# Two-layer decoder mixing recurrent heads, with dense and expert feed-forward layers

A Trainium2 kernel in raw Bass, and a series of changes to it. Each change is traced through the code, then its result is given.

Activations stay in `X`, with features on partitions and 288 tokens on the free dimension, while weight panels are loaded into slots of `UP` and counted by `full[s]`. In each layer the tensor engine projects 14 panels into `PS` banks 0 to 3, and the scalar and vector engines copy each panel's two banks into `proj`, counted by `ev_a` and `ev_d`. `mix` then runs the recurrent and attention-like heads, four output panels are added to `X` scaled by `ALPHA`, and a layer norm follows. Layer 0 ends with a dense gated feed-forward block, and layer 1 ends with eight experts whose down projections are added into `YE` under `moe_y`. Ordering between engines comes from explicit semaphores: each wait names a running count, with `A_IN`, `D_IN`, `D_OUT`, `D_UP` and `D_DOWN` as the counts at which the phases begin.

## The inputs

The reference program's inputs, by name, type and shape:

~~~text
x_prompt: float32 [1, 256, 1024]
x_sample: float32 [8, 4, 1024]
state_rglru_h: float32 [2, 8, 256]
state_rglru_conv: float32 [2, 8, 3, 256]
state_mlstm_C: float32 [2, 8, 4, 64, 64]
state_mlstm_n: float32 [2, 8, 4, 64]
state_mlstm_m: float32 [2, 8, 4]
state_ret_S: float32 [2, 8, 4, 64, 64]
state_hgrn_S: float32 [2, 8, 4, 64, 64]
w_in: float32 [2, 1024, 3592]
w_out: float32 [2, 1024, 1024]
ln_mix_g: float32 [2, 1024]
ln_mix_b: float32 [2, 1024]
ln_ffn_g: float32 [2, 1024]
ln_ffn_b: float32 [2, 1024]
conv_w: float32 [2, 4, 256]
conv_b: float32 [2, 256]
lru_wr: float32 [2, 4, 64, 64]
lru_br: float32 [2, 256]
lru_wi: float32 [2, 4, 64, 64]
lru_bi: float32 [2, 256]
lru_lambda: float32 [2, 256]
mlstm_bi: float32 [2, 4]
mlstm_bf: float32 [2, 4]
mlstm_norm_g: float32 [2, 256]
ret_norm_g: float32 [2, 256]
hgrn_lb: float32 [2, 256]
hgrn_norm_g: float32 [2, 256]
ffn_w1: float32 [1, 1024, 2816]
ffn_w3: float32 [1, 1024, 2816]
ffn_w2: float32 [1, 2816, 1024]
moe_router: float32 [1, 1024, 8]
moe_router_b: float32 [1, 8]
moe_w1: float32 [1, 8, 1024, 1408]
moe_w3: float32 [1, 8, 1024, 1408]
moe_w2: float32 [1, 8, 1408, 1024]
~~~

## The kernel

This version passes the check below. Parts that the changes do not touch are left out, as marked.

~~~python
from contextlib import ExitStack
from types import SimpleNamespace
import numpy as np
import concourse.bass as bass
from concourse import mybir
F32 = mybir.dt.float32
U32 = mybir.dt.uint32
ALU = mybir.AluOpType
ACT = mybir.ActivationFunctionType
AX_X = mybir.AxisListType.X
P = 128
D, KT = 1024, 8
SEQ, NB, DSEQ = 256, 8, 4
NS = NB * DSEQ
T = SEQ + NS
DEPTH, GW, NH, HD = 2, 256, 4, 64
PAST = 2048
D_FF, NE, D_FE = 2816, 8, 1408
FT_E = D_FE // P
GATE_COL = 2 * GW + 4 * GW
NPT = 28
XA, GA, QB, KB, VB, OB, QC, KC, VC, GC, QD, FD, ID, GD = range(0, NPT, 2)
ALPHA = (2.0 * DEPTH) ** 0.25
LN_EPS, HEAD_EPS = 1e-5, 1e-6
TINY = 2.0 ** -60
WP = 3 + SEQ + NB * (3 + DSEQ)
WC = WP - 3
SC = 3 + SEQ
WS = SEQ + P + NS
LEVELS = (64, 32, 16, 8, 4, 2, 1)
NEG = -1e30
U_IN, U_OUT = (0, 33), (14, 47)
U_UP, U_DOWN, U_MOE = 18, 29, 51
U_EXP = FT_E + KT
UP_SLOTS = ((6, 7), (0, 1))
DOWN_SLOTS = ((2, 3, 4), (8, 9, 10))
E_SLOTS = (0, 1, 6, 7, 8, 9, 10, 2, 3, 4, 5)
LOADS_MOE = (19, 19, 4, 4, 4, 2, 6, 6, 2, 2, 2) + (0,) * 6
LOADS_L1 = (12, 12, 3, 3, 3, 1, 6, 6, 2, 2, 2)
A_IN = (1, 15)
D_IN, D_OUT = (1, 34), (15, 48)
D_UP, D_DOWN = 19, 30
N_INPUTS = 13 + 3 + 3
STORES = 3 * 3 + 2 + 6
VEC = {}
for _name, _rows in (("ln_mix_g", 16), ("ln_mix_b", 16), ("ln_ffn_g", 16), ("ln_ffn_b", 16), ("conv_w", 16),
                     ("conv_b", 4), ("lru_br", 4), ("lru_bi", 4), ("lru_lambda", 4), ("mlstm_norm_g", 4),
                     ("ret_norm_g", 4), ("hgrn_norm_g", 4), ("hgrn_lb", 4)):
    VEC[_name] = (sum(r for _, r in VEC.values()), _rows)
NVEC = sum(r for _, r in VEC.values())
def shape_tables():
    parts, where, at = [], {}, 0
    def put(name, a):
        nonlocal at
        a = np.asarray(a, np.float32)
        full = np.zeros((P,) + a.shape[1:], np.float32)
        full[:a.shape[0]] = a
        flat = full.reshape(P, -1)
        where[name] = (at, a.shape[0], a.shape[1:])
        parts.append(flat)
        at += flat.shape[1]
    r = np.arange(P)
    put("ident", np.eye(P))
# ... lines 64 to 67 left out
    pos = np.concatenate([np.arange(SEQ), PAST + np.tile(np.arange(DSEQ), NB)]).astype(np.float32)
# ... lines 69 to 106 left out
def decoder_kernel(nc, A, out, tab, where):
    with ExitStack() as ctx:
        def sb(name, shape):
            return ctx.enter_context(nc.sbuf_tensor(name, shape, F32))
        sems = {}
        class Sems:
            def get(self, name):
                if name not in sems:
                    sems[name] = ctx.enter_context(nc.semaphore(name))
                return sems[name]
            __getattr__ = get
        S = Sems()
        UP = sb("up_slots", [P, 11, 2048])
        OV = sb("overlay", [P, 11264])
        TB = sb("tables", [P, tab.shape[1]])
        X = sb("x", [P, KT, T])[:, :, :]
        VE = sb("vectors", [P, NVEC])
        STC = sb("state_cols", [P, 160])
        OUTC = sb("out_cols", [P, 96])
        MB = sb("mix_or_moe", [P, 8576])
        WG = sb("gate_weights", [P, KT, 8])
        LW = sb("lru_weights", [P, 2, 2, P])
        GB = sb("mlstm_gate_bias", [NH, 2, DEPTH])
        M0 = sb("mlstm_m", [NH, DEPTH, NB])
        M1 = sb("mlstm_m_new", [NH, 1 + NB])
        SM = sb("small", [P, 640])
        LC = sb("layer_consts", [P, 16])
        RW = sb("router", [P, KT, NE])
        RB = sb("router_bias", [P, NE])
        PS = ctx.enter_context(nc.psum_tensor("ps", [P, 8, 512], F32))
        def tb(name):
            at, rows, shape = where[name]
            n = int(np.prod(shape))
            a = TB[0:rows, at:at + n]
            if len(shape) == 2:
                a = a.rearrange("p (a b) -> p a b", a=shape[0])
            return a
        def cut(buf, at, *shape):
            a = buf[:, at:at + int(np.prod(shape))]
            if len(shape) == 2:
                a = a.rearrange("p (a b) -> p a b", a=shape[0])
            if len(shape) == 3:
                a = a.rearrange("p (a b c) -> p a b c", a=shape[0], b=shape[1])
            if len(shape) == 4:
                a = a.rearrange("p (a b c d) -> p a b c d", a=shape[0], b=shape[1], c=shape[2])
            return a
# ... lines 153 to 156 left out
        ROWS = OV[0:NH, (NPT + KT) * T:11264]
        hid = cut(OV, 0, 22, T)
        sil = cut(OV, 22 * T, 4, T)
        SQ = cut(OV, 0, KT, T)
        RSTD = cut(OV, KT * T, 1, T)[:, 0]
        SDEV = cut(OV, KT * T + T, 1, T)[:, 0]
# ... lines 163 to 168 left out
        R = [scr[:, 640 * i:640 * i + 640] for i in range(9)]
        VT = cut(MB, 0, 3, 6 * P)
        KTK = cut(MB, 2304, 2, 3, 2 * P)
        S0 = cut(MB, 3840, 3, 2 * NB * HD)
        WT = cut(MB, 6912, NH, WS)
        hid_e = cut(MB, 0, FT_E, T)
        sil_e = cut(MB, 3168, 2, T)
        YE = cut(MB, 3744, KT, T)
        GBC = cut(MB, 6048, NE, T)
        vec = {name: VE[:, at:at + n] for name, (at, n) in VEC.items()}
        def slot(s):
            return UP[:, s, :].rearrange("p (k n) -> p k n", k=8)
# ... lines 181 to 189 left out
        PFIN = sb("prompt_states", [P, 3, 2, HD])
        OROW = sb("out_rows", [96, P])
        QH = sb("sample_queries", [P, 2, 2, NS])
        GE = sb("end_decay", [P, 2, 1 + NB])
# ... lines 194 to 203 left out
        C2 = [R[i][:, 0:2 * T].rearrange("p (a t) -> p a t", a=2) for i in range(9)]
        rotmp = MB[:, 6912:6912 + 4 * T].rearrange("p (a t) -> p a t", a=4)
        Vm = scr[0:NS, 0:4 * NB * HD].rearrange("p (h b v) -> p h b v", h=NH, b=NB)
        E = scr[:, 3840:3840 + NH * WS].rearrange("p (h w) -> p h w", h=NH)
        embc = R[4][:, 0:640].rearrange("p (a w) -> p a w", a=2)
        TH = scr[:, 2560:2560 + 6 * T].rearrange("p (a t) -> p a t", a=6)
        AT = WT.rearrange("p h w -> p (h w)")[:, 0:1024].rearrange("p (c h i) -> p c h i", c=2, h=NH)
        ATs = WT.rearrange("p h w -> p (h w)")[0:NS, 1024:1024 + NH * NS].rearrange("p (h i) -> p h i", h=NH)
        Y = proj[:, QC:QC + 6]
        Y_RET, Y_ML, Y_HG = 0, 2, 4
        SQ6 = proj[:, QB:QB + 6]
        SD6 = proj[:, QD:QD + 6]
        NL = len(LEVELS) + 1
        LG, PR, EQ, TM, SEL, PX = (SM[:, 24 * i:24 * i + 24].rearrange("p (t e) -> p t e", t=3) for i in range(6))
        T3 = [SM[:, 144 + 3 * i:147 + 3 * i] for i in range(6)]
        GTOK = SM[:, 168:192].rearrange("p (t e) -> p t e", t=3)
        GROW = SM[0:NE, 200:200 + T]
        block = ctx.enter_context(nc.Block())
        def level_view(x, s):
            w = SEQ if s >= DSEQ else T
            b = x[:, :, 0:w].rearrange("p a (n h s) -> p a n h s", h=2, s=s)
            return b[:, :, :, 0], b[:, :, :, 1]
        def state_view(ap, l, b0, nb):
            return ap[l, b0:b0 + nb].rearrange("b (p h) d v -> (h d) p b v", h=2)
        def s0(kind):
            return S0[:, kind].rearrange("p (a b v) -> p a b v", a=2, b=NB)
        @block.sync
        def _(sp):
            sp.dma_start(TB[:, :], tab).then_inc(S.tables_in, 16)
            for name, (at, n) in VEC.items():
                src = A[name]
                src = src.rearrange("l c (w p) -> (l c w) p", p=P) if len(src.shape) == 3 else \
                    src.rearrange("l (w p) -> (l w) p", p=P)
                sp.dma_start(vrows[at:at + n, :], src).then_inc(S.inputs_in, 16)
            sp.dma_start(srows[0:96, :], A["state_rglru_conv"].rearrange("l b c (w p) -> (l b c w) p", p=P)
                         ).then_inc(S.inputs_in, 16)
# ... lines 240 to 247 left out
            def refill(s, dst, src):
                sp.dma_start(dst, src).then_inc(full[s], 16)
            def in_panel(l, u, h):
                skip = 8 if isinstance(u, int) and u >= 6 else 0
                refill(h, slot(h), w_in[l][:, :, u * 256 + skip:u * 256 + skip + 256])
# ... lines 253 to 270 left out
                    def up_panel(h, c):
                        for s, w in zip(UP_SLOTS[h], (f_w1, f_w3)):
                            refill(s, slot(s), w[0][:, :, c])
# ... lines 274 to 361 left out
                def store(dst, src, **kw):
                    pool.dma_start(dst, src, **kw).then_inc(S.states_stored, 16)
# ... lines 364 to 382 left out
        def _(pe):
            def mm(o, lhsT, rhs, start=True, stop=True):
                return pe.matmul(o, lhsT, rhs, start=start, stop=stop)
            def tr(o, src, k):
                return pe.transpose(o, src, ident[0:k, 0:k])
# ... lines 388 to 398 left out
            def layer_norm(q, src, summed, count):
                pe.wait_ge(summed, count)
                for k in range(KT):
                    last = mm(PS[:, 6, 0:T], tb("lnmean"), src[:, k], k == 0, k == KT - 1)
                last.then_inc(S.ln_mean_ps, 1)
                for k in range(KT):
                    if k % 4 == 0:
                        pe.wait_ge(S.ln_sq, 2 * q + k // 4 + 1)
                    last = mm(PS[:, 7, 0:T], tb("lnmean"), SQ[:, k], k == 0, k == KT - 1)
                last.then_inc(S.ln_var_ps, 1)
            def tile_out(bank, w, nk, rhs, k0=0, kend=None):
                kend = nk if kend is None else kend
                for k in range(nk):
                    last = mm(PS[:, bank, 0:T], w(k), rhs[:, k0 + k], k0 + k == 0, k0 + k == kend - 1)
                return last
            def mix(l):
# ... lines 415 to 418 left out
                last.then_inc(S.g_ps, 1)
                pe.wait_ge(S.ev_a, A_IN[l] + 14)
                pe.wait_ge(S.ev_d, D_IN[l] + 14)
                for t in range(3):
                    n = P if t < 2 else NS
# ... lines 424 to 441 left out
                def rows_of(h):
                    return HD * (h % 2), h // 2
                def scores(q, k, ready):
                    for h in range(NH):
                        r, p = rows_of(h)
                        kk, qq = proj[r:r + HD, k + p], proj[r:r + HD, q + p]
                        mm(PS[:, h, 0:SEQ], kk[:, 0:P], qq[:, 0:SEQ])
                        mm(PS[:, h, SEQ:SEQ + P], kk[:, P:SEQ], qq[:, P:SEQ])
                        last = mm(PS[0:NS, h, SEQ + P:WS], kk[:, SEQ:T], qq[:, SEQ:T])
                    last.then_inc(ready, 1)
                def keys(src, ready):
                    for t in range(3):
                        n = P if t < 2 else NS
                        for p in range(2):
                            at = (t % 2) * 256 + p * P
                            last = tr(PS[0:n, 6 + t // 2, at:at + P], src(p)[:, t * P:t * P + n], P)
                    last.then_inc(ready, 1)
                def outputs(bank, kind, v, carry):
                    for h in range(NH):
                        r, p = rows_of(h)
                        o = PS[r:r + HD, bank + p]
                        mm(o[:, 0:SEQ], v(0, h), WT[:, h, 0:SEQ], True, False)
                        mm(o[:, P:SEQ], v(1, h), WT[:, h, SEQ:SEQ + P], False, True)
                        mm(o[:, SEQ:T], v(2, h), WT[0:NS, h, SEQ + P:WS], True, False)
                        for b in range(NB):
                            c = slice(DSEQ * b, DSEQ * b + DSEQ)
                            last = mm(o[:, SEQ + DSEQ * b:SEQ + DSEQ * b + DSEQ], carry(r, p, b),
                                      QH[r:r + HD, kind, p, c], False, b == NB - 1)
                    return last
                def value(kind):
                    return lambda t, h: VT[0:(P if t < 2 else NS), t, kind * 256 + h * HD:kind * 256 + h * HD + HD]
                def key(buf, t, h):
                    return KTK[0:(P if t < 2 else NS), buf, t, h * HD:h * HD + HD]
                def sample_states(buf, bank):
                    for h in range(NH):
                        r, p = rows_of(h)
                        last = mm(PS[r:r + HD, bank + p, :], key(buf, 2, h), Vm[:, h].rearrange("p b v -> p (b v)"))
                    return last
# ... lines 480 to 527 left out
                    for c, n, rhs in ((p * HD, HD, lambda t: value(0)(t, h)), (P + p, 1, lambda t: onesc[:, 0:1])):
                        o = PS[r:r + HD, 6, c:c + n]
                        mm(o, key(0, 0, h), rhs(0), True, False)
                        mm(o, key(0, 1, h), rhs(1), False, True)
                    mm(PS[r:r + HD, 6, P + 8 + 8 * p:P + 16 + 8 * p], key(0, 2, h), tb("batchmask"))
                pe.wait_ge(S.vm_m, done)
                sample_states(0, 2).then_inc(S.mst_ps, 1)
                pe.wait_ge(S.my_done, done)
                pe.wait_ge(S.mst_done, done)
                for e in range(NL):
                    lo = 2 * (e % 2)
                    pe.wait_ge(S.hl_ready, (NL - 1) * l + min(e + 1, NL - 1))
                    if e >= 2:
                        pe.wait_ge(S.hl_done, NL * l + e - 1)
                    qq, kk = (C2[lo], C2[lo + 1]) if e < NL - 1 else (C2[5], C2[4])
                    for h in range(NH):
                        r, p = rows_of(h)
                        for c in range(2):
                            last = mm(PS[:, lo + h % 2, (2 * c + p) * P:(2 * c + p) * P + P],
                                      kk[r:r + HD, p, c * P:c * P + P], qq[r:r + HD, p, c * P:c * P + P])
                        if e >= NL - 3:
                            last = mm(PS[0:NS, 4 + lo + h % 2, p * NS:p * NS + NS], kk[r:r + HD, p, SEQ:T],
                                      qq[r:r + HD, p, SEQ:T])
                    last.then_inc(S.hl_ps, 1)
                pe.wait_ge(S.hk_ready, done)
                keys(lambda p: C2[8][:, p], S.hk_ps)
                pe.wait_ge(S.hk_done, done)
                for c in range(2):
                    for h in range(NH):
                        r, p = rows_of(h)
                        last = mm(PS[r:r + HD, 6 + c, p * HD:p * HD + HD], key(0, c, h), value(2)(c, h))
                    last.then_inc(S.hc_ps, 1)
                pe.wait_ge(S.hl_done, NL * done)
                pe.wait_ge(S.hc_done, done)
                for h in range(NH):
                    r, p = rows_of(h)
                    o = PS[r:r + HD, 4 + p]
                    mm(o[:, 0:P], value(2)(0, h), AT[:, 0, h])
                    mm(o[:, P:SEQ], value(2)(1, h), AT[:, 1, h], True, False)
                    mm(o[:, P:SEQ], SC0[r:r + HD, p], C2[7][r:r + HD, p, P:SEQ], False, True)
                    mm(o[:, SEQ:T], value(2)(2, h), ATs[:, h], True, False)
                    for b in range(NB):
                        c = slice(SEQ + DSEQ * b, SEQ + DSEQ * b + DSEQ)
# ... lines 571 to 586 left out
            for l in range(DEPTH):
                pe.wait_ge(S.ev_a, A_IN[l])
                pe.wait_ge(S.ev_d, D_IN[l])
                if l:
                    pe.wait_ge(S.x_ready_a, 2 * l)
                    pe.wait_ge(S.x_ready_d, 2 * l)
                with pe.Fori(0, 7) as i:
                    for h in range(2):
                        pe.wait_ge(full[h], i * 16 + 16 * ((LOADS_L1[h] if l else 0) + 1))
                        pe.wait_ge(S.ev_a, i * 2 + (A_IN[l] + h - 1))
                        pe.wait_ge(S.ev_d, i * 2 + (D_IN[l] + h - 1))
                        for b in range(2):
                            last = tile_out(2 * h + b, lambda k: slot(h)[:, k, b * P:b * P + P], KT, X)
# ... lines 600 to 602 left out
                for u in range(4):
                    s = 2 + u
                    pe.wait_ge(full[s], 16 * ((LOADS_L1[s] if l else 0) + 1))
                    if u >= 2:
                        pe.wait_ge(S.ev_d, D_OUT[l] + u - 1)
                    for b in range(2):
                        last = tile_out(2 * (u % 2) + b, lambda k: slot(s)[:, k, b * P:b * P + P], KT, mixed)
                    last.then_inc(S.ps, 1)
                pe.wait_ge(S.orow_done, l + 1)
                layer_norm(2 * l, X, S.ev_d, D_OUT[l] + 4)
                pe.wait_ge(S.x_ready_a, 2 * l + 1)
                pe.wait_ge(S.x_ready_d, 2 * l + 1)
                if l == 0:
                    def up(n, h):
                        for j, s in enumerate(UP_SLOTS[h]):
                            pe.wait_ge(full[s], n * 8 + (16 * ((0, 7)[h] + 1) - 8 * h))
                            for b in range(2):
                                last = tile_out(4 * h + 2 * j + b, lambda k: slot(s)[:, k, b * P:b * P + P], KT, X)
                        last.then_inc(S.ps, 1)
                    pe.wait_ge(S.ev_d, D_UP)
                    with pe.Fori(0, 5) as i:
                        for h in range(2):
                            pe.wait_ge(S.ev_d, i * 2 + (D_UP + h - 1))
                            up(i * 2 + h, h)
                    pe.wait_ge(S.ev_d, D_UP + 9)
                    up(10, 0)
                    pe.wait_ge(S.ev_d, D_UP + 11)
                    for m in range(4):
                        if m >= 2:
                            pe.wait_ge(S.ev_d, D_DOWN + m - 1)
                        for j, s in enumerate(DOWN_SLOTS[m % 2]):
                            before = (1, 0)[m % 2] + m // 2
# ... lines 635 to 639 left out
                        last.then_inc(S.ps, 1)
                    layer_norm(1, X, S.ev_d, D_DOWN + 4)
            pe.wait_ge(S.small_in, 16 * 5)
            for t in range(3):
# ... lines 644 to 648 left out
            for t in range(3):
                n = P if t < 2 else NS
                last = tr(PS[0:NE, 1, t * P:t * P + n], GTOK[0:n, t], n)
            last.then_inc(S.gt_ps, 1)
            pe.wait_ge(S.gt_done, 1)
            for e in range(NE):
                mm(PS[:, e, 0:T], ident[0:NE, e:e + 1].to_broadcast([NE, P]), GROW).then_inc(S.gbc_ps, 1)
            pe.wait_ge(S.gbc_done, 1)
            with pe.Fori(0, NE) as e:
                for ft in range(FT_E):
                    s = E_SLOTS[ft]
                    pe.wait_ge(full[s], e * 32 + (16 * LOADS_MOE[s] + 32))
                    if ft >= 2:
                        pe.wait_ge(S.moe_h, e * FT_E + (ft - 1))
                    for b in range(2):
                        last = tile_out(2 * (ft % 2) + b, lambda k: slot(s)[:, k, b * P:b * P + P], KT, X)
                    last.then_inc(S.ps, 1)
                pe.wait_ge(S.moe_h, e * FT_E + FT_E)
                for j in range(6):
                    pe.wait_ge(full[11 + j], e * 16 + 16)
                for m in range(KT):
                    pe.wait_ge(S.moe_y, e * KT + max(m - 1, 0))
                    tile_out(4 + m % 2, lambda k: W2[:, k, m * P:m * P + P], FT_E, hid_e).then_inc(S.ps, 1)
            layer_norm(3, YE, S.moe_y, NE * KT)
            pe.wait_ge(S.x_ready_a, 4)
            pe.wait_ge(S.x_ready_d, 4)
            for t in range(3):
                n = P if t < 2 else NS
                for k in range(KT):
                    last = tr(PS[0:n, 2 * t + k // 4, (k % 4) * P:(k % 4) * P + P], X[:, k, t * P:t * P + n], P)
            last.then_inc(S.y_ps, 1)
        @block.scalar
        def _(act):
            def f(o, i, fn, **kw):
                return act.activation(o, i, fn, **kw)
            act.wait_ge(S.x_ps, 1)
            f(X[:, 4:8, 0:P], PS[:, 3, :].rearrange("p (k t) -> p k t", k=4), ACT.Copy)
            f(X[:, 4:8, P:SEQ], PS[:, 5, :].rearrange("p (k t) -> p k t", k=4), ACT.Copy)
            f(X[:, 4:8, SEQ:T], PS[:, 7, :].rearrange("p (k t) -> p k t", k=4)[:, :, 0:NS], ACT.Copy
              ).then_inc(S.ev_a, 1)
            act.wait_ge(S.prep_e, 1)
            f(N0S[:, 0:4], N0S[:, 0:4], ACT.Exp).then_inc(S.prep_exp, 1)
            act.wait_ge(S.prep_s, 1)
            f(N0S[:, 40:44], N0S[:, 40:44], ACT.Exp).then_inc(S.prep_exp, 1)
            def layer_norm(q, l, g, b):
                for h in range(2):
                    act.wait_ge(S.ln_xc, 2 * q + h + 1)
                    f(SQ[:, 4 * h:4 * h + 4], X[:, 4 * h:4 * h + 4], ACT.Square).then_inc(S.ln_sq, 1)
                act.wait_ge(S.ln_var_ps, q + 1)
                f(SDEV, PS[:, 7, 0:T], ACT.Sqrt, bias=LN_EPS).then_inc(S.ln_sd, 1)
                act.wait_ge(S.ln_xn, q + 1)
                for k in range(4):
                    last = f(X[:, k], X[:, k], ACT.Identity, scale=vec[g][:, KT * l + k:KT * l + k + 1],
                             bias=vec[b][:, KT * l + k:KT * l + k + 1])
                last.then_inc(S.x_ready_a, 1)
            def mix(l):
                done = l + 1
                act.wait_ge(S.v_ps, done)
                for t in range(3):
                    n = P if t < 2 else NS
                    for i in range(2):
# ... lines 710 to 770 left out
            for l in range(DEPTH):
                with act.Fori(0, 7) as i:
                    for h in range(2):
                        act.wait_ge(S.ps, i * 2 + (U_IN[l] + h + 1))
                        f(proj[:, bass.ds(i * 4 + 2 * h, 1), :], PS[:, 2 * h:2 * h + 1, 0:T], ACT.Copy
                          ).then_inc(S.ev_a, 1)
                act.wait_ge(S.ev_a, A_IN[l] + 14)
                act.wait_ge(S.ev_d, D_IN[l] + 14)
                mix(l)
                layer_norm(2 * l, l, "ln_mix_g", "ln_mix_b")
                if l == 0:
                    def up(n, h):
                        act.wait_ge(S.ps, n + (U_UP + 1))
                        act.wait_ge(S.ev_d, n + (D_UP - 1))
                        f(sil[:, 2 * h:2 * h + 2], PS[:, 4 * h:4 * h + 2, 0:T], ACT.Silu).then_inc(S.sl, 1)
                    with act.Fori(0, 5) as i:
# ... lines 787 to 807 left out
                n = P if t < 2 else NS
                last = f(xtok[0:n, t, 0:512], PS[0:n, 2 * t, :], ACT.Copy)
            last.then_inc(S.y_rows_a, 1)
        @block.vector
        def _(v):
            chain = [0]
            def link(ins):
                chain[0] += 1
                ins.then_inc(S.dve_chain, 1)
                v.wait_ge(S.dve_chain, chain[0])
            def sig(ins, s, n):
                ins.then_inc(s, 1)
                v.wait_ge(s, n)
            tt, ts, stt, cp = v.tensor_tensor, v.tensor_scalar, v.scalar_tensor_tensor, v.tensor_copy
            M, AD, SU, MX, MN = ALU.mult, ALU.add, ALU.subtract, ALU.max, ALU.min
            v.wait_ge(S.cols_ps, 1)
            cp(VE[:, :], PS[:, 0, 0:NVEC])
            link(cp(STC[:, :], PS[:, 1, 0:160]))
            v.wait_ge(S.x_ps, 1)
            cp(X[:, 0:4, 0:P], PS[:, 2, :].rearrange("p (k t) -> p k t", k=4))
            cp(X[:, 0:4, P:SEQ], PS[:, 4, :].rearrange("p (k t) -> p k t", k=4))
            cp(X[:, 0:4, SEQ:T], PS[:, 6, :].rearrange("p (k t) -> p k t", k=4)[:, :, 0:NS]).then_inc(S.ev_d, 1)
            lam = vec["lru_lambda"]
            e_, z, y2, pl, t0 = (N0S[:, 4 * i:4 * i + 4] for i in range(5))
            hlb = vec["hgrn_lb"]
            mx2, d2 = N0S[:, 24:26], N0S[:, 40:44]
            link(stt(t0, lam, -1.0, lam, M, MX))
            sig(ts(e_, t0, -1.0, None, M), S.prep_e, 1)
            link(tt(mx2, hlb[:, 0:2], hlb[:, 2:4], MX))
            tt(d2[:, 0:2], hlb[:, 0:2], mx2, SU)
            sig(tt(d2[:, 2:4], hlb[:, 2:4], mx2, SU), S.prep_s, 1)
            v.wait_ge(S.prep_exp, 2)
            link(ts(t0, e_, 2.0, None, AD))
            link(v.reciprocal(t0, t0))
            link(tt(z, e_, t0, M))
            link(tt(y2, z, z, M))
            link(ts(pl, y2, 1.0 / 19, 1.0 / 17, M, AD))
            for n in (15, 13, 11, 9, 7, 5, 3, 1):
                link(tt(pl, pl, y2, M))
                link(ts(pl, pl, 1.0 / n, None, AD))
            link(tt(pl, pl, z, M))
            link(ts(t0, lam, -1.0, 0.0, M, MX))
            link(stt(t0, pl, 2.0, t0, M, AD))
# ... lines 851 to 865 left out
            def layer_norm(q, l, src, g, b):
                v.wait_ge(S.ln_mean_ps, q + 1)
                for h in range(2):
                    k = slice(4 * h, 4 * h + 4)
                    sig(tt(X[:, k], src[:, k], PS[:, 6, 0:T].unsqueeze(1).to_broadcast([P, 4, T]), SU),
                        S.ln_xc, 2 * q + h + 1)
                v.wait_ge(S.ln_sd, q + 1)
                link(v.reciprocal(RSTD, SDEV))
                rb4 = RSTD.unsqueeze(1).to_broadcast([P, 4, T])
                tt(X[:, 0:4], X[:, 0:4], rb4, M).then_inc(S.ln_xn, 1)
                link(tt(X[:, 4:8], X[:, 4:8], rb4, M))
                for k in range(4, 8):
                    last = ts(X[:, k], X[:, k], vec[g][:, KT * l + k:KT * l + k + 1],
                              vec[b][:, KT * l + k:KT * l + k + 1], M, AD)
                last.then_inc(S.x_ready_d, 1)
            def mix(l):
# ... lines 882 to 886 left out
                v.memset(xpad[:, :, 0:3], 0.0)
                cp(xpad[:, :, 3:SC], proj[:, XA:XA + 2, 0:SEQ])
                cp(xs[:, :, :, 3:7], proj[:, XA:XA + 2, SEQ:T].rearrange("p a (b t) -> p a b t", b=NB))
                link(cp(xs[:, :, :, 0:3], STC[:, 48 * l:48 * l + 48].rearrange("p (b c w) -> p w b c", b=NB, c=3)))
                cw, cb, xc = vec["conv_w"], vec["conv_b"], A2["xc"]
                for j in range(4):
# ... lines 893 to 901 left out
                last.then_inc(S.xc_ready, 1)
                cp(OUTC[:, 0:6].rearrange("p (c w) -> p w c", c=3), xpad[:, :, SEQ:SEQ + 3])
                cp(OUTC[:, 6:54].rearrange("p (b c w) -> p w b c", b=NB, c=3), xs[:, :, :, 4:7])
                v.wait_ge(S.g_ps, done)
                cp(gsb, PS[0:8, 6, 0:T]).then_inc(S.g_sb, 1)
                v.wait_ge(S.gif_ps, done)
                v.wait_ge(S.small_in, 80)
# ... lines 909 to 921 left out
                link(tt(N0S[0:NH, 48:56], rlf[:, SEQ:T:DSEQ], M0[:, l, :], AD))
                link(cp(rlf, rli))
                link(tt(rlf[:, SEQ:T:DSEQ], rli[:, SEQ:T:DSEQ], N0S[0:NH, 48:56], MX))
                link(v.tensor_tensor_scan(rm, rtmp, rlf, 0.0, AD, MX))
                cp(M1[:, 0:1], rm[:, SEQ - 1:SEQ])
                cp(M1[:, 1:1 + NB], rm[:, SEQ + DSEQ - 1:T:DSEQ])
                tt(rli, rli, rb, SU)
                link(tt(rb, rb, rm, SU))
# ... lines 930 to 975 left out
                link(last)
                cp(OUTC[:, 54:56], hh[:, :, SEQ - 1])
                cp(OUTC[:, 56:72].rearrange("p (b w) -> p w b", b=NB), hh[:, :, SC + DSEQ - 1:WC:3 + DSEQ])
                v.wait_ge(S.gl_tanh, done)
                link(ts(C2[7], C2[7], 0.5, 0.5, M, AD))
# ... lines 981 to 985 left out
                v.wait_ge(S.ry_ps, done)
                cp(Y[:, Y_RET:Y_RET + 2], PS[:, 4:6, 0:T]).then_inc(S.ry_done, 1)
                v.wait_ge(S.rst_ps, done)
                cp(PFIN[:, 1], PS[:, 6, 0:P].rearrange("p (a v) -> p a v", a=2))
                for p in range(2):
                    st = S0[:, 1, 512 * p:512 * p + 512]
                    last = stt(st, st, tb("retstate")[:, p:p + 1], PS[:, p, :], M, AD)
                last.then_inc(S.rst_done, 1)
                v.wait_ge(S.mcol_ps, done)
                cp(mcol[:, 0:2], PS[:, 7, 0:16].rearrange("p (t k h) -> p t k h", t=2, k=2))
                sig(cp(mcol[0:NS, 2], PS[0:NS, 7, 16:24].rearrange("p (k h) -> p k h", k=2)), S.mcol_done, done)
                v.wait_ge(S.mb_done, done)
                tt(QH[:, 0], proj[:, QB:QB + 2, SEQ:T], embc[:, :, T:T + NS], M).then_inc(S.mq_done, 1)
# ... lines 999 to 1012 left out
                link(stt(ym, PS[:, 0:2, 0:T], -1.0, ym, M, MX))
                link(v.reciprocal(ym, ym))
                sig(tt(ym, ym, PS[:, 4:6, 0:T], M), S.my_done, done)
                v.wait_ge(S.mst_ps, done)
                cp(PFIN[:, 0], PS[:, 6, 0:P].rearrange("p (a v) -> p a v", a=2))
                cp(OUTC[:, 72:74], PS[:, 6, P:P + 2])
                cs = embc[:, :, T + DSEQ - 1:T + NS:DSEQ]
                n0 = STC[:, 128 + 16 * l:144 + 16 * l].rearrange("p (b w) -> p w b", b=NB)
                tt(tmp, n0, cs, M)
                for p in range(2):
                    last = tt(s0(0)[:, p], s0(0)[:, p], cs[:, p].unsqueeze(2).to_broadcast([P, NB, HD]), M)
                link(last)
                tt(OUTC[:, 74:90].rearrange("p (b w) -> p w b", b=NB), tmp,
                   PS[:, 6, P + 8:P + 24].rearrange("p (w b) -> p w b", w=2), AD).then_inc(S.outc_done, 1)
                for p in range(2):
                    st = S0[:, 0, 512 * p:512 * p + 512]
                    last = tt(st, st, PS[:, 2 + p, :], AD)
                last.then_inc(S.mst_done, 1)
                k_, q_, b_ = C2[4], C2[5], C2[6]
                ts(k_, proj[:, FD:FD + 2], -1.0, 80.0, M, MN).then_inc(S.hf_ready, 1)
                v.memset(scr[:, 0:2560], 0.0)
                link(v.memset(MB[:, 6912:8576], 0.0))
                v.wait_ge(S.hf_exp, done)
                link(ts(q_, k_, 1.0, None, AD))
                link(v.reciprocal(q_, q_))
                for p in range(2):
                    c = 2 * l + p
                    link(stt(k_[:, p], k_[:, p], LC[:, 8 + c:9 + c], q_[:, p], M, M))
                    last = ts(q_[:, p], q_[:, p], LC[:, 8 + c:9 + c], LC[:, 4 + c:5 + c], M, AD)
                link(last)
                ts(C2[7], q_, TINY, None, MX)
                ts(C2[8], q_, TINY, 1.0 / TINY, MN, M).then_inc(S.hg_ready, 1)
                v.wait_ge(S.hq_tanh, done)
                link(ts(q_, q_, 0.5, 0.5, M, AD))
                link(tt(q_, q_, proj[:, QD:QD + 2], M))
                v.wait_ge(S.hg_ln, done)
                link(tt(C2[7], C2[7], C2[8], AD))
                for p in range(2):
                    last = v.tensor_tensor_scan(b_[:, p], tb("keep128"), C2[7][:, p], 0.0, M, AD)
                link(last)
                def boundary(e):
                    s = LEVELS[e]
                    w = SEQ if s >= DSEQ else T
                    bv = b_[:, :, 0:w].rearrange("p a (n s) -> p a n s", s=2 * s)
                    xv = C2[7 + e % 2][:, :, 0:w].rearrange("p a (n s) -> p a n s", s=2 * s)
                    ref = bv[:, :, :, s - 1:s].to_broadcast([P, 2, w // (2 * s), 2 * s])
                    tt(xv, bv, ref, SU).then_inc(S.hx, 1)
                def merge(e):
                    lo = 2 * (e % 2)
                    v.wait_ge(S.hl_ps, NL * l + e + 1)
                    if l or e:
                        v.wait_ge(S.hl_done, NL * l + e)
                    mask = tb("levels")[:, e].bitcast(U32)
                    for odd in range(2):
                        last = v.copy_predicated(AT[:, :, odd:NH:2, :],
                                                 mask.unsqueeze(1).unsqueeze(1).to_broadcast([P, 2, 2, P]),
                                                 PS[:, lo + odd, :].rearrange("p (c a i) -> p c a i", c=2, a=2))
                        if e >= NL - 3:
                            last = v.copy_predicated(
                                ATs[:, odd:NH:2], mask[0:NS, 0:NS].unsqueeze(1).to_broadcast([NS, 2, NS]),
                                PS[0:NS, 4 + lo + odd, 0:2 * NS].rearrange("p (a i) -> p a i", a=2))
                    last.then_inc(S.hl_done, 1)
                boundary(0)
                for e, s in enumerate(LEVELS):
                    if e + 1 < len(LEVELS):
                        boundary(e + 1)
                    v.wait_ge(S.hz, len(LEVELS) * l + e + 1)
                    lo = 2 * (e % 2)
                    x, q, k, qo, ko = (level_view(z, s) for z in (C2[7 + e % 2], q_, k_, C2[lo], C2[lo + 1]))
                    tt(qo[1], q[1], x[1], M)
                    tt(ko[0], k[0], x[0], M).then_inc(S.hl_ready, 1)
# ... lines 1084 to 1096 left out
                v.wait_ge(S.hk_ps, done)
                cp(KTK[:, 0, 0:2, :], PS[:, 6, :].rearrange("p (t c) -> p t c", t=2))
                cp(KTK[0:NS, 0, 2, :], PS[0:NS, 7, 0:256]).then_inc(S.hk_done, 1)
                v.wait_ge(S.hc_ps, 2 * l + 1)
                sig(cp(SC0[:, :, :], PS[:, 6, 0:P].rearrange("p (a v) -> p a v", a=2)), S.hc_done, done)
                v.wait_ge(S.hc_ps, 2 * l + 2)
                for p in range(2):
                    stt(PFIN[:, 2, p], SC0[:, p], GE[:, p, 0:1], PS[:, 7, HD * p:HD * p + HD], M, AD)
                v.wait_ge(S.hy_ps, done)
                cp(Y[:, Y_HG:Y_HG + 2], PS[:, 4:6, 0:T])
                for p in range(2):
                    last = tt(s0(2)[:, p], s0(2)[:, p], GE[:, p, 1:1 + NB].unsqueeze(2).to_broadcast([P, NB, HD]), M)
# ... lines 1109 to 1131 left out
            for l in range(DEPTH):
                with v.Fori(0, 7) as i:
                    for h in range(2):
                        v.wait_ge(S.ps, i * 2 + (U_IN[l] + h + 1))
                        cp(proj[:, bass.ds(i * 4 + (2 * h + 1), 1), :], PS[:, 2 * h + 1:2 * h + 2, 0:T]
                           ).then_inc(S.ev_d, 1)
                v.wait_ge(S.ev_d, D_IN[l] + 14)
                v.wait_ge(S.ev_a, A_IN[l] + 14)
                mix(l)
                for u in range(4):
                    v.wait_ge(S.ps, U_OUT[l] + u + 1)
                    x2 = X[:, 2 * u:2 * u + 2]
                    stt(x2, x2, ALPHA, PS[:, 2 * (u % 2):2 * (u % 2) + 2, 0:T], M, AD).then_inc(S.ev_d, 1)
                v.wait_ge(S.ev_d, D_OUT[l] + 4)
                layer_norm(2 * l, l, X, "ln_mix_g", "ln_mix_b")
                if l == 0:
                    def up(n, t0, h):
                        v.wait_ge(S.sl, n + 1)
                        tt(hid[:, t0, :], sil[:, 2 * h:2 * h + 2], PS[:, 4 * h + 2:4 * h + 4, 0:T], M).then_inc(S.ev_d, 1)
                    with v.Fori(0, 5) as i:
                        for h in range(2):
# ... lines 1153 to 1156 left out
                    for m in range(4):
                        v.wait_ge(S.ps, U_DOWN + m + 1)
                        x2 = X[:, 2 * m:2 * m + 2]
                        stt(x2, x2, ALPHA, PS[:, 2 * (m % 2):2 * (m % 2) + 2, 0:T], M, AD).then_inc(S.ev_d, 1)
                    v.wait_ge(S.ev_d, D_DOWN + 4)
                    layer_norm(1, 0, X, "ln_ffn_g", "ln_ffn_b")
            v.wait_ge(S.x_ready_a, 3)
# ... lines 1164 to 1171 left out
            def bc(x):
                return x.unsqueeze(2).to_broadcast([P, 3, NE])
            def red(o, i, op):
                link(v.tensor_reduce(o, i, AX_X, op))
# ... lines 1176 to 1181 left out
            link(tt(PR, PR, bc(T3[1]), M))
            link(cp(PX, PR))
            for n in range(2):
                red(T3[2], PX, MX)
# ... lines 1186 to 1196 left out
            with v.Fori(0, NE) as e:
# ... lines 1198 to 1204 left out
                for m in range(KT):
                    v.wait_ge(S.ps, e * U_EXP + (U_MOE + FT_E + m + 1))
                    tt(YE[:, m], YE[:, m], PS[:, 4 + m % 2, 0:T], AD).then_inc(S.moe_y, 1)
            v.wait_ge(S.moe_y, NE * KT)
            layer_norm(3, 1, YE, "ln_ffn_g", "ln_ffn_b")
            v.wait_ge(S.y_ps, 1)
# ... lines 1211 to 1214 left out
_INS = ["x_prompt", "x_sample", "state_rglru_h", "state_rglru_conv", "state_mlstm_C", "state_mlstm_n",
# ... lines 1216 to 1219 left out
def _outs():
    outs = [("y_prompt", (1, SEQ, D)), ("y_sample", (NB, DSEQ, D))]
    for who, b in (("prompt", 1), ("sample", NB)):
        outs += [(f"{who}_rglru_h", (DEPTH, b, GW)), (f"{who}_rglru_conv", (DEPTH, b, 3, GW)),
                 (f"{who}_mlstm_C", (DEPTH, b, NH, HD, HD)), (f"{who}_mlstm_n", (DEPTH, b, NH, HD)),
                 (f"{who}_mlstm_m", (DEPTH, b, NH)), (f"{who}_ret_S", (DEPTH, b, NH, HD, HD)),
                 (f"{who}_hgrn_S", (DEPTH, b, NH, HD, HD))]
    return outs
def kernel(**inputs):
# ... lines 1229 to 1232 left out
    for name in _INS:
        a = np.ascontiguousarray(inputs[name])
        arrays[f"in_{name}"] = a
        args[name] = nc.dram_tensor(f"in_{name}", a.shape, mybir.dt.from_np(a.dtype), kind="ExternalInput").ap()
    tables, where = shape_tables()
    arrays["in_shape_tables"] = tables
    tab = nc.dram_tensor("in_shape_tables", tables.shape, F32, kind="ExternalInput").ap()
    out = {n: nc.dram_tensor(f"out_{n}", s, F32, kind="ExternalOutput").ap() for n, s in _outs()}
# ... lines 1241 to 1244 left out
~~~

## The check

Each version is built for the chip and then run in the instruction-level simulator with its race detector on. The run must end, and the outputs must be finite and agree with the reference within bounds. A version can fail by a data race (a PSUM bank conflict among them), a semaphore race, a deadlock, NaN or inf, wrong values, a read of memory that it has not written, or a refusal by the build. The simulator fills memory that was never written with NaN and refuses most reads of bytes that still belong to an earlier tile.

## Change 1, to the kernel above

This one passes the check and is taken as given; a later change starts from it.

~~~diff
--- before.py
+++ after.py
@@ -37,9 +37,9 @@
 E_SLOTS = (0, 1, 6, 7, 8, 9, 10, 2, 3, 4, 5)
 LOADS_MOE = (19, 19, 4, 4, 4, 2, 6, 6, 2, 2, 2) + (0,) * 6
 LOADS_L1 = (12, 12, 3, 3, 3, 1, 6, 6, 2, 2, 2)
-A_IN = (1, 15)
-D_IN, D_OUT = (1, 34), (15, 48)
-D_UP, D_DOWN = 19, 30
+A_IN = (2, 16)
+D_IN, D_OUT = (2, 35), (16, 49)
+D_UP, D_DOWN = 20, 31
 N_INPUTS = 13 + 3 + 3
 STORES = 3 * 3 + 2 + 6
 VEC = {}
@@ -667,7 +667,8 @@
                 for j in range(6):
                     pe.wait_ge(full[11 + j], e * 16 + 16)
                 for m in range(KT):
-                    pe.wait_ge(S.moe_y, e * KT + max(m - 1, 0))
+                    if m >= 2:
+                        pe.wait_ge(S.moe_y, e * KT + (m - 1))
                     tile_out(4 + m % 2, lambda k: W2[:, k, m * P:m * P + P], FT_E, hid_e).then_inc(S.ps, 1)
             layer_norm(3, YE, S.moe_y, NE * KT)
             pe.wait_ge(S.x_ready_a, 4)
@@ -685,7 +686,7 @@
             f(X[:, 4:8, 0:P], PS[:, 3, :].rearrange("p (k t) -> p k t", k=4), ACT.Copy)
             f(X[:, 4:8, P:SEQ], PS[:, 5, :].rearrange("p (k t) -> p k t", k=4), ACT.Copy)
             f(X[:, 4:8, SEQ:T], PS[:, 7, :].rearrange("p (k t) -> p k t", k=4)[:, :, 0:NS], ACT.Copy
-              ).then_inc(S.ev_a, 1)
+              ).then_inc(S.ev_a, 2)
             act.wait_ge(S.prep_e, 1)
             f(N0S[:, 0:4], N0S[:, 0:4], ACT.Exp).then_inc(S.prep_exp, 1)
             act.wait_ge(S.prep_s, 1)
@@ -826,7 +827,7 @@
             v.wait_ge(S.x_ps, 1)
             cp(X[:, 0:4, 0:P], PS[:, 2, :].rearrange("p (k t) -> p k t", k=4))
             cp(X[:, 0:4, P:SEQ], PS[:, 4, :].rearrange("p (k t) -> p k t", k=4))
-            cp(X[:, 0:4, SEQ:T], PS[:, 6, :].rearrange("p (k t) -> p k t", k=4)[:, :, 0:NS]).then_inc(S.ev_d, 1)
+            cp(X[:, 0:4, SEQ:T], PS[:, 6, :].rearrange("p (k t) -> p k t", k=4)[:, :, 0:NS]).then_inc(S.ev_d, 2)
             lam = vec["lru_lambda"]
             e_, z, y2, pl, t0 = (N0S[:, 4 * i:4 * i + 4] for i in range(5))
             hlb = vec["hgrn_lb"]
~~~

## Change 2, to the kernel above

~~~diff
--- before.py
+++ after.py
@@ -685,7 +685,7 @@
             f(X[:, 4:8, 0:P], PS[:, 3, :].rearrange("p (k t) -> p k t", k=4), ACT.Copy)
             f(X[:, 4:8, P:SEQ], PS[:, 5, :].rearrange("p (k t) -> p k t", k=4), ACT.Copy)
             f(X[:, 4:8, SEQ:T], PS[:, 7, :].rearrange("p (k t) -> p k t", k=4)[:, :, 0:NS], ACT.Copy
-              ).then_inc(S.ev_a, 1)
+              ).then_inc(S.ev_a, 2)
             act.wait_ge(S.prep_e, 1)
             f(N0S[:, 0:4], N0S[:, 0:4], ACT.Exp).then_inc(S.prep_exp, 1)
             act.wait_ge(S.prep_s, 1)
~~~

The scalar engine's last copy into `X[:, 4:8, SEQ:T]` now increments `ev_a` by 2 instead of 1, while `A_IN` and the `ev_d` side keep their values. Two things are to be checked: whether the `ev_a` wait in the tensor engine's `Fori(0, 7)` holds bank `2 * h` until its copy into `proj` has finished, and whether the wait for `A_IN[l] + 14` covers the last such copy before `mix`.

In layer 0 the line `pe.wait_ge(S.ev_a, i * 2 + (A_IN[l] + h - 1))` asks for 2i + h. For `i = 1`, `h = 0` that is 2, and the panel is about to rewrite bank 0, which the scalar engine copies into `proj` for `i = 0`, `h = 0`. The copy into `X` alone now brings `ev_a` to 2, and the `proj` copy makes it 3. The neighbouring `ev_d` wait, also 2, does require the vector engine's copy of the first panel, but that copy reads bank 1. Both copies start from the same `S.ps` count and neither waits for the other. So the tensor engine can write bank 0 while the scalar engine still reads it on the same partitions: a data race, and on the chip a bank collision.

The later wait for `A_IN[0] + 14` is 15, while the fourteen copies now end at 16. It is met after thirteen, leaving the copy into `proj` row 26 uncovered. That fault comes only after the loop, so bank 0 is met first.

Verdict: it fails with a data race.

Result: the version failed with a data race.

~~~text
PsumBankConflict: PSUM bank conflict (core 0): PE WRITE(ps) and the earlier Activation READ(ps) both use PSUM bank 0, partitions 0-31, and nothing orders them: the earlier instruction is Activation instruction #6 and engine PE is only synchronized with Activation instructions through #5. Two engines may not access one 2048-byte PSUM bank within the same 32-partition quadrant at the same time, reads included and whether or not their bytes overlap (here partitions 0-127 on Activation and 0-127 on PE): the bank is one single-ported RAM per partition and the hardware does not arbitrate. On trn2 the NEFF runs to completion and NRT reports TRAINIUM_NC_ERROR_TYPE_PSUM_COLLISION (NRT_EXEC_COMPLETED_WITH_ERR, code 1004), a colliding read can return corrupted data and a colliding Activation or DVE write is mostly dropped; measured for every pairing of a PE write, an Activation read or write and a DVE read or write in one block, clean across quadrants and across banks. Order the two with a semaphore wait, or put them on different banks. (neuron-cc's scheduler fences such pairs, in a pass concourse does not run; Tile serializes the accesses to each PSUM bank.)
[cut]
~~~

## Change 3, to the kernel above

~~~diff
--- before.py
+++ after.py
@@ -1031,7 +1031,7 @@
                 k_, q_, b_ = C2[4], C2[5], C2[6]
                 ts(k_, proj[:, FD:FD + 2], -1.0, 80.0, M, MN).then_inc(S.hf_ready, 1)
                 v.memset(scr[:, 0:2560], 0.0)
-                link(v.memset(MB[:, 6912:8576], 0.0))
+                v.memset(MB[:, 6912:8576], 0.0)
                 v.wait_ge(S.hf_exp, done)
                 link(ts(q_, k_, 1.0, None, AD))
                 link(v.reciprocal(q_, q_))
~~~

The memset of `MB[:, 6912:8576]` is no longer wrapped in `link`, so it neither increments `dve_chain` nor is followed by a wait on it. Two things are to be checked: whether the counts that later `link` calls wait for equal the increments made on `dve_chain`, and whether both memsets have finished before any later access to `AT`, `ATs` and `C2[0]` to `C2[3]`.

`link` adds one to `chain[0]`, attaches one `dve_chain` increment to its instruction and waits for that count. Dropping the call removes one count and one increment together in each `mix(l)`. The next call, `link(ts(q_, k_, 1.0, None, AD))`, therefore waits for the number that its own instruction supplies, and every later pair agrees in the same way.

The memsets clear `scr[:, 0:2560]`, four blocks of 640 columns holding `C2[0]` to `C2[3]`, and `MB[:, 6912:8576]`, the 4 × 416 columns of `WT` under `AT` and `ATs`. Up to the first write of `C2[0]`, the vector instructions that follow write only `q_`, `k_`, `b_`, `C2[7]` and `C2[8]`, all from `scr` column 2560 up. Nine `link` waits pass before `tt(qo[1], q[1], x[1], M)` first writes `C2[0]`. The Trainium skill's VectorE page says a semaphore or one intervening Vector instruction removes the stale read between consecutive instructions, and both stand here. The tensor engine reads `C2[lo]` only after `S.hl_ready`, raised later still, and `merge` writes `AT` and `ATs` only after `S.hl_ps`. Both memsets have finished by then.

Verdict: it passes the check.

Result: the version passed the check.

## Change 4, on top of change 1

~~~diff
--- before.py
+++ after.py
@@ -667,8 +667,7 @@
                 for j in range(6):
                     pe.wait_ge(full[11 + j], e * 16 + 16)
                 for m in range(KT):
-                    if m >= 2:
-                        pe.wait_ge(S.moe_y, e * KT + (m - 1))
+                    pe.wait_ge(S.moe_y, e * KT + max(m - 1, 0))
                     tile_out(4 + m % 2, lambda k: W2[:, k, m * P:m * P + P], FT_E, hid_e).then_inc(S.ps, 1)
             layer_norm(3, YE, S.moe_y, NE * KT)
             pe.wait_ge(S.x_ready_a, 4)
~~~

The tensor engine again waits on `moe_y` for every `m` of the down projection, at `e * KT + max(m - 1, 0)`, where it had waited only for `m >= 2`. Two things are to be checked: whether the vector engine can reach each awaited `moe_y` count without the `ps` increment that follows that wait, and whether each count covers the last read of `PS` bank `4 + m % 2` before `tile_out` rewrites it.

Add `m` of expert `e` waits for `S.ps` at 19e + 51 + 11 + m + 1. When the tensor engine reaches the wait for tile `m`, it has already signalled 19e + 62 + m. For `m >= 2` the wait names 8e + m - 1, completed by add `m - 2`, which needs only 19e + 62 + m - 1. For `m` 0 and 1 it names 8e, the end of expert `e - 1`. That expert's tile 7 already waited for six adds, so the vector engine had by then entered its add loop; adds 6 and 7 need at most 19e + 51, signalled before expert `e` began. No awaited count depends on the tile behind the wait, so no circle forms.

Add `m` reads bank `4 + m % 2`. Tile 0 rewrites bank 4, last read by add 6 of the previous expert at count 8e - 1, and tile 1 rewrites bank 5, last read by add 7 at 8e. From tile 2 on, the last reader is add `m - 2`, at 8e + m - 1 exactly. For `e = 0` both early waits ask for 0, since no add has read, and `pe.wait_ge(S.gbc_done, 1)` still precedes the loop.

Verdict: it passes the check.

Result: the version passed the check.
